# A change to a kernel

A Trainium2 kernel in Tile. Each change is traced through the code before it is run; then its result is given, and at the end why.

## The inputs

From the reference program:

~~~python
D_MODEL = 1024
BATCH = 1
SEQ = 512
DEPTH = 1
D_RNN = D_MODEL // 2
N_RNN_BLOCKS = 8
RNN_BLOCK = D_RNN // N_RNN_BLOCKS
CONV_WIDTH = 4
CONV_LEFT = 2
LRU_C = 8.0
N_ATTN_HEADS = 8
HEAD_DIM = 64
D_ATTN = N_ATTN_HEADS * HEAD_DIM
DILATED_PATTERNS = ((128, 1), (512, 4), (2048, 16))
Q_BLOCK = 128
N_BUCKETS = 32
MAX_DISTANCE = 1024
D_MIX = D_RNN + D_ATTN
D_IN = 2 * D_RNN + 3 * D_ATTN
D_FF = 4 * D_MODEL
EPS = 1e-6
NEG_INF = -1e30
kernel_name = "hybrid_rglru_dilated_attn_block"
_drawn_inputs = setup_inputs
def setup_inputs(seed: int = 0) -> dict:
    key = jax.random.key(seed)
    ks = jax.random.split(key, 24)
    f32 = jnp.float32
    def nrm(k, shape, s):
        return jax.random.normal(k, shape, f32) * s
    def gain(k, shape):
        return 1.0 + 0.02 * jax.random.normal(k, shape, f32)
    def lam(k):
        u = jax.random.uniform(k, (DEPTH, D_RNN), f32, minval=0.9, maxval=0.999)
        s = u ** (1.0 / LRU_C)
        return jnp.log(s) - jnp.log1p(-s)
    return {
        "x": jax.random.normal(ks[0], (BATCH, SEQ, D_MODEL), f32),
        "attn_norm_g": gain(ks[1], (DEPTH, D_MODEL)),
        "w_in": nrm(ks[2], (DEPTH, D_MODEL, D_IN), D_MODEL ** -0.5),
        "conv_w": nrm(ks[3], (DEPTH, CONV_WIDTH, D_RNN), CONV_WIDTH ** -0.5),
        "conv_b": nrm(ks[4], (DEPTH, D_RNN), 0.01),
        "lru_wa_fwd": nrm(ks[5], (DEPTH, N_RNN_BLOCKS, RNN_BLOCK, RNN_BLOCK), RNN_BLOCK ** -0.5),
        "lru_ba_fwd": nrm(ks[6], (DEPTH, D_RNN), 0.01),
        "lru_wx_fwd": nrm(ks[7], (DEPTH, N_RNN_BLOCKS, RNN_BLOCK, RNN_BLOCK), RNN_BLOCK ** -0.5),
        "lru_bx_fwd": nrm(ks[8], (DEPTH, D_RNN), 0.01),
        "lru_lam_fwd": lam(ks[9]),
        "lru_wa_bwd": nrm(ks[10], (DEPTH, N_RNN_BLOCKS, RNN_BLOCK, RNN_BLOCK), RNN_BLOCK ** -0.5),
        "lru_ba_bwd": nrm(ks[11], (DEPTH, D_RNN), 0.01),
        "lru_wx_bwd": nrm(ks[12], (DEPTH, N_RNN_BLOCKS, RNN_BLOCK, RNN_BLOCK), RNN_BLOCK ** -0.5),
        "lru_bx_bwd": nrm(ks[13], (DEPTH, D_RNN), 0.01),
        "lru_lam_bwd": lam(ks[14]),
        "rel_bias": nrm(ks[15], (N_BUCKETS, N_ATTN_HEADS), 0.5),
        "norm_rnn_g": gain(ks[16], (DEPTH, D_RNN)),
        "norm_attn_g": gain(ks[17], (DEPTH, D_ATTN)),
        "w_out": nrm(ks[18], (DEPTH, D_MIX, D_MODEL), D_MIX ** -0.5),
        "mlp_norm_g": gain(ks[19], (DEPTH, D_MODEL)),
        "w_up": nrm(ks[20], (DEPTH, D_MODEL, D_FF), D_MODEL ** -0.5),
        "w_down": nrm(ks[21], (DEPTH, D_FF, D_MODEL), D_FF ** -0.5),
        "final_norm_g": gain(ks[22], (D_MODEL,)),
    }
def setup_inputs(seed=0):
    import zlib
    import numpy as np
    out = dict(_drawn_inputs(seed))
    spreads = {}
    factors = {'lru_ba_fwd': 41.056,
     'lru_bx_fwd': 31.713,
     'lru_ba_bwd': 41.651,
     'lru_bx_bwd': 30.773,
     'norm_rnn_g': 74.933,
     'norm_attn_g': 79.315,
     'mlp_norm_g': 14.172,
     'final_norm_g': 22.615}
    for name, (base, spread) in spreads.items():
        noise = np.random.default_rng([zlib.crc32(name.encode()), seed]).standard_normal(out[name].shape)
        drawn = base * np.exp(spread * noise) if base else spread * noise
        out[name] = __import__('jax').numpy.asarray(drawn.astype(out[name].dtype))
    for name, factor in factors.items():
        out[name] = (out[name] * factor).astype(out[name].dtype)
    return out
~~~

## The kernel

This version passes the check below. Parts that the changes do not touch are left out, as marked.

~~~python
import math
from collections import deque
from contextlib import ExitStack
import numpy as np
import concourse.bass as bass
import concourse.tile as tile
from concourse import mybir
from concourse._compat import with_exitstack
from concourse.masks import make_identity
FT = mybir.dt.float32
FR = mybir.dt.float32r
AF = mybir.ActivationFunctionType
OP = mybir.AluOpType
P = 128
S = 512
D = 1024
KD = D // P
NH = 8
DH = 64
NBUCK = 32
MAXD = 1024
PATTERNS = ((128, 1), (512, 4), (2048, 16))
EPS = 1e-6
LRU_C = 8.0
NEG = -1e30
DFF = 4096
NF = DFF // P
HF = NF // 2
VEC = {}
_o = 0
for _n, _w in (("ag", 8), ("w0", 4), ("w1", 4), ("w2", 4), ("w3", 4), ("cb", 4),
               ("ba0", 4), ("bx0", 4), ("ba1", 4), ("bx1", 4), ("lam", 8),
               ("yg", 8), ("mg", 8)):
    VEC[_n] = _o
    _o += _w
NVEC = _o
def bias_onehot():
    rel = np.arange(-(S - 1), S)
    m = np.zeros(rel.shape, np.int64)
    for window, dil in PATTERNS:
        half = window // (2 * dil)
        m += (rel % dil == 0) & (np.abs(rel) <= half * dil)
    nb = NBUCK // 2
    me = nb // 2
    n = np.abs(rel)
    nf = np.maximum(n, 1).astype(np.float32)
    large = me + (np.log(nf / np.float32(me)) / np.float32(math.log(MAXD / me))
                  * np.float32(nb - me)).astype(np.int32)
    large = np.minimum(large, nb - 1)
    bucket = np.where(rel > 0, nb, 0) + np.where(n < me, n, large)
    oh = np.zeros((NBUCK + 1, 2 * S), np.float32)
    oh[NBUCK, :] = NEG
    idx = np.arange(rel.size)
    keep = m > 0
    oh[bucket[keep], idx[keep]] = 1.0
    oh[NBUCK, idx[keep]] = np.log(m[keep].astype(np.float64)).astype(np.float32)
    return oh
@with_exitstack
def hybrid_kernel(ctx: ExitStack, tc, xT, xn, w_in, w_v, w_out, w_up, w_dn, gates, vecs, rel, onehot, fg, out):
    nc = tc.nc
    consts = ctx.enter_context(tc.tile_pool(name="consts", bufs=1))
    big = ctx.enter_context(tc.tile_pool(name="big", bufs=1))
    stream = ctx.enter_context(tc.tile_pool(name="stream", bufs=3))
# ... lines 64 to 69 stand in the diff
    lastact = {}
    def queue_after(ins, key):
        for prev in lastact.get(key, []):
            tc.add_manual_dep(ins.ins if hasattr(ins, "ins") else ins, (prev.ins if hasattr(prev, "ins") else prev).name,
                              mybir.DependencyInfo(mybir.DependencyClass.NoSync, mybir.DependencyReason.DATA),
                              reason="one activation table at a time")
    def g_(name, dt=FT, shape=(P, S)):
        return work.tile(list(shape), dt, name=name, tag="g", bufs=NG)
    def small(name, w):
        return work.tile([P, w], FT, name=name, tag="sm%d" % w, bufs=8)
    def ps_(name, tag):
        return psum.tile([P, S], FT, name=name, tag=tag, bufs={"pj": 4, "gs": 2, "et": 2}[tag])
    def f(t):
        return t.bitcast(FT)
    vt = consts.tile([P, NVEC], FT, name="vt")
    nc.scalar.dma_start(vt, vecs)
    def vec(n, i):
        return vt[:, VEC[n] + i:VEC[n] + i + 1]
    ones = consts.tile([P, P], FT, name="ones")
    nc.vector.memset(ones, 1.0)
    epsb = consts.tile([P, 1], FT, name="epsb")
    nc.vector.memset(epsb, EPS)
    ident = consts.tile([P, P], FT, name="ident")
    make_identity(nc, ident)
    mhalf = consts.tile([P, 4], FT, name="mhalf")
    nc.gpsimd.memset(mhalf, -0.5)
    warm = consts.tile([P, 1], FT, name="warm")
    act(warm, epsb, AF.Exp)
    pwarm = ps_("pwarm", "et")
    for _ in range(6):
        nc.tensor.matmul(pwarm[:, :P], lhsT=ones, rhs=ones, start=True, stop=True)
    def softplus_consts():
        lam = vt[:, VEC["lam"]:VEC["lam"] + 8]
        e8 = small("e8", 8)
        stt(e8, lam, -1.0, lam, op0=OP.mult, op1=OP.max)
        act(e8, e8, AF.Exp, scale=-1.0)
        z = small("z8", 8)
        nc.vector.tensor_scalar(z, e8, 2.0, None, op0=OP.add)
        nc.vector.reciprocal(z, z)
        nc.vector.tensor_tensor(z, z, e8, op=OP.mult)
        z2 = small("z28", 8)
        nc.vector.tensor_tensor(z2, z, z, op=OP.mult)
        pl = small("pl8", 8)
        nc.vector.tensor_scalar(pl, z2, 1.0 / 19, None, op0=OP.mult)
        for c in (17, 15, 13, 11, 9, 7, 5, 3):
            stt(pl, pl, 1.0 / c, z2, op0=OP.add, op1=OP.mult)
        stt(pl, pl, 1.0, z, op0=OP.add, op1=OP.mult)
        sp = small("sp8", 8)
        nc.vector.tensor_scalar(sp, lam, -1.0, 0.0, op0=OP.mult, op1=OP.max)
        stt(sp, pl, 2.0, sp, op0=OP.mult, op1=OP.add)
        cneg = consts.tile([P, 8], FT, name="cneg")
        nc.vector.tensor_scalar(cneg, sp, -LRU_C, None, op0=OP.mult)
        chalf = consts.tile([P, 8], FT, name="chalf")
        nc.vector.tensor_scalar(chalf, sp, 0.5 * LRU_C, None, op0=OP.mult)
# ... lines 124 to 133 stand in the diff
    for h in range(2):
        for c in range(4):
            chunks.append(w_out[h, c])
    for h in range(2):
        for ff in range(HF):
            chunks.append(w_up[h * HF + ff])
# ... lines 140 to 146 stand in the diff
        r = stream.tile([P, 1024], FT, name="wraw", tag="wraw", bufs=3)
        nc.sync.dma_start(r, chunks[i])
        raws[i] = r
    def emit_conv(i):
        r = raws.pop(i)
# ... lines 152 to 163 stand in the diff
            emit_dma(st["dma"])
            st["dma"] += 1
        while st["cv"] < min(len(chunks), i + 4):
            emit_conv(st["cv"])
            st["cv"] += 1
    def mm3(o, a, b, first, last):
        nc.tensor.matmul(o, lhsT=a[0], rhs=b[0], start=first, stop=False)
        nc.tensor.matmul(o, lhsT=a[0], rhs=b[1], start=False, stop=False)
        nc.tensor.matmul(o, lhsT=a[1], rhs=b[0], start=False, stop=last)
    h_hi = big.tile([P, KD, S], FR, name="h_hi", tag="bigA")
    h_lo = big.tile([P, KD, S], FR, name="h_lo", tag="bigB")
    xs = [g_("xk") for _ in range(KD)]
    r0 = stream.tile([P, 1024], FT, name="wraw", tag="wraw", bufs=3)
    r1 = stream.tile([P, 1024], FT, name="wraw", tag="wraw", bufs=3)
    def ldx(k):
        nc.sync.dma_start(xs[k], xT[k])
    def ldw(r, c, lo, hi):
        nc.sync.dma_start(r[:, lo * P:hi * P], chunks[c][:, lo * P:hi * P])
    w0 = tuple(stream.tile([P, 1024], FR, name="w" + n, tag="w" + n, bufs=4) for n in ("hi", "lo"))
    w1 = tuple(stream.tile([P, 1024], FR, name="w" + n, tag="w" + n, bufs=4) for n in ("hi", "lo"))
    splits[0], splits[1] = w0, w1
    st["dma"] = 2
    st["cv"] = 2
    def cvw(w, r, lo, hi):
        sl = slice(lo * P, hi * P)
        act(w[0][:, sl], r[:, sl], AF.Copy)
        nc.vector.tensor_tensor(w[1][:, sl], r[:, sl], f(w[0])[:, sl], op=OP.subtract)
    def cvx(k):
        act(h_hi[:, k, :], xs[k], AF.Copy, scale=vec("ag", k))
        stt(h_lo[:, k, :], xs[k], vec("ag", k), f(h_hi)[:, k, :], op0=OP.mult, op1=OP.subtract)
    ssn_ = [consts.tile([P, 4], FT, name="ssn_%d" % n) for n in range(2)]
    def sumsq(tt, n):
        t = g_("xnat")
        nc.sync.dma_start(t, xn[tt, n])
        act(t, t, AF.Square, accum_out=ssn_[n][:, tt:tt + 1])
    ldx(0)
    ldw(r0, 0, 0, 2)
    ldw(r1, 1, 0, 2)
    ldx(1)
    ldw(r0, 0, 2, 4)
    ldx(2)
    ldw(r1, 1, 2, 4)
    ldx(3)
    ldw(r0, 0, 4, 8)
    ldx(4)
    ldw(r1, 1, 4, 8)
    ldx(5)
    ldx(6)
    ldx(7)
    cvx(0)
    cvw(w0, r0, 0, 2)
    cvw(w1, r1, 0, 2)
    cvx(1)
    cvw(w0, r0, 2, 4)
    cvx(2)
    cvw(w1, r1, 2, 4)
    cvx(3)
    cvw(w0, r0, 4, 8)
    cvx(4)
    cvw(w1, r1, 4, 8)
    cvx(5)
    cvx(6)
    cvx(7)
    for tt in range(4):
        for n in range(2):
            sumsq(tt, n)
    def hk(k):
        return (h_hi[:, k, :], h_lo[:, k, :])
    def wk(c, k):
        hi, lo = splits[c]
        return (hi[:, k * P:(k + 1) * P], lo[:, k * P:(k + 1) * P])
    pa, pb = ps_("pxr", "pj"), ps_("pxr", "pj")
    for k in range(KD):
        mm3(pa, wk(0, k), hk(k), k == 0, k == KD - 1)
        mm3(pb, wk(1, k), hk(k), k == 0, k == KD - 1)
    def fan(t, c, n, w):
        base = t[:, c:c + 1]
        return bass.AP(tensor=base.tensor, offset=base.offset, ap=[base.ap[0]] + ([[1, n]] if n > 1 else []) + [[0, w]])
    def rows_of(cols, tag):
        pr = ps_("prow", tag)
        for tt in range(4):
            nc.tensor.transpose(pr[:, tt * P:(tt + 1) * P], cols(tt), ident)
        return pr
    def rstd_cols(ssc, n):
        v = small("rv", 4)
        nc.vector.tensor_scalar(v, ssc, 1.0 / n, EPS, op0=OP.mult, op1=OP.add)
        r = consts.tile([P, 4], FT, name="rcol_%d" % st["rc"])
        st["rc"] += 1
        nc.gpsimd.tensor_tensor(r, v, mhalf, op=OP.pow)
        return r
    def row_tile(cols, tag):
        pr = rows_of(lambda tt: fan(cols, tt, 1, P), tag)
        r = g_("rrow")
        act(r, pr, AF.Copy)
        return r
    def col_sums(ss, tag):
        pc = ps_("pcs", tag)
        for tt in range(4):
            nc.tensor.matmul(pc[:, tt:tt + 1], lhsT=ss[:, tt * P:(tt + 1) * P], rhs=ones[:, 0:1], start=True, stop=True)
        return pc[:, 0:4]
    pump(1)
# ... lines 265 to 271 stand in the diff
    for i in range(2):
        nc.scalar.dma_start(oht[i], onehot[:, i * S:(i + 1) * S])
    nbd = dram.tile([NH, 2 * S], FT, name="nbd")
    def bias_prep():
        for i in range(2):
            pbz = ps_("pbias", "et")
            nc.tensor.matmul(pbz[0:NH, :], lhsT=relt, rhs=oht[i], start=True, stop=True)
            nbs = g_("nbs", shape=(NH, S))
            act(nbs, pbz[0:NH, :], AF.Copy, scale=-1.0)
            nc.scalar.dma_start(nbd[:, i * S:(i + 1) * S], nbs)
    tws = {}
    def load_tw(h):
        t = work.tile([P, 896], FT, name="tw", tag="tw", bufs=4)
        ap = bass.AP(tensor=nbd.tensor, offset=nbd.offset + h * 2 * S, ap=[[1, P], [1, 896]])
        nc.sync.dma_start(t, ap)
        tws[h] = t
    xc, xch, xcl, gt = {}, {}, {}, {}
    gwt, gact = {}, {}
    def gate_weights(t):
        raw = g_("gwr")
        nc.sync.dma_start(raw, gates[t])
        hi, lo = g_("gwh", FR), g_("gwl", FR)
        act(hi, raw, AF.Copy)
        nc.gpsimd.tensor_tensor(lo, raw, f(hi), op=OP.subtract)
        gwt[t] = (hi, lo)
    def conv(t, pp):
        xr = g_("xr")
        nc.vector.tensor_tensor(xr, pp, rstd, op=OP.mult)
        c = g_("xc")
        act(c, xr, AF.Identity, scale=vec("w2", t), bias=vec("cb", t))
        stt(c[:, 2:], xr[:, :S - 2], vec("w0", t), c[:, 2:], op0=OP.mult, op1=OP.add)
        stt(c[:, 1:], xr[:, :S - 1], vec("w1", t), c[:, 1:], op0=OP.mult, op1=OP.add)
        stt(c[:, :S - 1], xr[:, 1:], vec("w3", t), c[:, :S - 1], op0=OP.mult, op1=OP.add)
        h, l = g_("xch", FR), g_("xcl", FR)
# ... lines 306 to 322 stand in the diff
            r = gact[t, 2 * d]
            a = g_("la")
            i1 = act(a, r, AF.Exp, scale=cneg[:, d * 4 + t:d * 4 + t + 1])
            queue_after(i1, "sig")
            i2 = act(r, r, AF.Tanh, scale=chalf[:, d * 4 + t:d * 4 + t + 1])
            lastact.setdefault("exp", []).extend([i1, i2])
            lru_a[t, d] = a
    def lru_sqrt(t):
        for d in range(2):
            i1 = act(gact[t, 2 * d], gact[t, 2 * d], AF.Sqrt)
            queue_after(i1, "exp")
            lastact.setdefault("sqrt", []).append(i1)
    def lru_gelu(t):
# ... lines 336 to 357 stand in the diff
        q = g_("ysq")
        act(q, y, AF.Square)
        if half in ssy:
            nc.vector.tensor_tensor(ssy[half], ssy[half], q, op=OP.add)
        else:
            ssy[half] = q
    def y_split(k, y):
        hi, lo = g_("yh", FR), g_("yl", FR)
        act(hi, y, AF.Copy, scale=vec("yg", k))
# ... lines 367 to 468 stand in the diff
            mn = small("mn", 1)
            nc.vector.tensor_tensor_reduce(t, pss[e], tws[h][:, c0:c0 + S], 1.0, 3.0e38, OP.add, OP.min, mn)
            i1 = act(t, t, AF.Exp, scale=-1.0, bias=mn, accum_out=zs[p][:, 2 * qt + e:2 * qt + e + 1])
            queue_after(i1, "gelu")
            lastact.setdefault("att", []).append(i1)
            en[h].append(t)
        if qt == 3:
            del qs[p], ks[p], tws[2 * p], tws[2 * p + 1]
    def att_t(h, jt):
# ... lines 478 to 519 stand in the diff
        def mk(k):
            def run():
                if k == 0:
                    pump(c)
                    o["p"] = ps_("pqk", tag)
                mm3(o["p"], wk(c, k), hk(k), k == 0, k == KD - 1)
                if k == KD - 1:
                    (k_evac if is_k else q_evac)(p, o["p"])
# ... lines 528 to 534 stand in the diff
        return hi[:, sl], lo[:, sl]
    def wo_thunks(half, c2):
        c = C_WO + half * 4 + c2
        o = {}
        def mk(j, k):
            def run():
                if k == 0:
                    if j == 0:
                        pump(c)
                    o["p"] = ps_("pwo", "pj")
                mm3(o["p"], wok(c, j, k), ycat[half * 4 + k], k == 0, k == 3)
                if k == 3:
                    cc = 2 * c2 + j
# ... lines 548 to 579 stand in the diff
                x1[cc] = xt[:, cc, :]
# ... lines 581 to 602 stand in the diff
            pump(c)
            pw[cc] = ps_("pwo", tags[cc])
        mm3(pw[cc], wok(c, cc % 2, k), ycat[4 + k], k == 0, k == 3)
    def wo_evac(cc):
        t = g_("wot")
        nc.vector.tensor_tensor(t, pw[cc], rr[1], op=OP.mult)
# ... lines 609 to 623 stand in the diff
    fgt = [g_("fgt") for _ in range(2)]
    for n in range(2):
        nc.sync.dma_start(fgt[n], bass.AP(tensor=fg.tensor, offset=fg.offset + n * S, ap=[[0, P], [1, S]]))
    x1n, ssn = {}, {}
    for tt in range(4):
        for n in range(2):
            x1n[tt, n] = None
    r2 = {}
    def x1_transpose(tt, n):
        pt = ps_("pxt", "gs")
        for j in range(4):
            nc.tensor.transpose(pt[:, j * P:(j + 1) * P], x1[4 * n + j][:, tt * P:(tt + 1) * P], ident)
        t = g_("x1n")
        act(t, pt, AF.Copy)
        x1n[tt, n] = t
        s = small("ssn", 1)
        scr = g_("scr")
        act(scr, t, AF.Square, accum_out=s)
        ssn[tt, n] = s
        if n == 1:
            r = consts.tile([P, 1], FT, name="r2_%d" % tt)
            nc.vector.tensor_tensor(r, ssn[tt, 0], s, op=OP.add)
            nc.vector.tensor_scalar(r, r, 1.0 / D, EPS, op0=OP.mult, op1=OP.add)
            nc.vector.reciprocal(r, r)
            r2[tt] = r
    amat = {}
    def h2k(k):
        return (h2h[:, k, :], h2l[:, k, :])
    def up_evac(ff, p):
        r = g_("relu")
        act(r, p, AF.Relu)
        nc.vector.tensor_tensor(r, r, r, op=OP.mult)
        hi, lo = g_("ah", FR), g_("al", FR)
        act(hi, r, AF.Copy)
        nc.vector.tensor_tensor(lo, r, f(hi), op=OP.subtract)
        amat[ff] = (hi, lo)
    sso = {}
    def fin_half(tt, n):
        s = small("sso", 1)
        scr = g_("scr")
        act(scr, x1n[tt, n], AF.Square, accum_out=s)
        sso[tt, n] = s
    def fin(tt):
        r = small("rf", 1)
        nc.vector.tensor_tensor(r, sso[tt, 0], sso[tt, 1], op=OP.add)
        act(r, r, AF.Sqrt, scale=1.0 / D, bias=epsb)
        nc.vector.reciprocal(r, r)
        for n in range(2):
            o = g_("ot")
            stt(o, x1n[tt, n], r, fgt[n], op0=OP.mult, op1=OP.mult)
            nc.sync.dma_start(out[tt * P:(tt + 1) * P, n * S:(n + 1) * S], o)
    for half in range(2):
        c0 = C_UP + half * 32
        start = 0
        if half == 0:
            pump(c0)
            pu = [ps_("pu", "pj"), ps_("pu", "pj")]
            for i in range(2):
                pump(c0 + i)
                for k in range(7):
                    mm3(pu[i], wk(c0 + i, k), h2k(k), k == 0, False)
            for i in range(2):
                mm3(pu[i], wk(c0 + i, 7), h2k(7), False, True)
                up_evac(i, pu[i])
            start = 2
        for ff in range(start, HF):
            pump(c0 + ff)
            p = ps_("pu", "pj")
            for k in range(KD):
                mm3(p, wk(c0 + ff, k), h2k(k), k == 0, k == KD - 1)
            up_evac(ff, p)
            if half == 0 and 2 <= ff < 10:
                x1_transpose((ff - 2) // 2, ff % 2)
        for n in range(2):
            dtag = ("gs", "gs", "et", "et") if n == 0 else ("pj",) * 4
            pd = [ps_("pd", dtag[tt]) for tt in range(4)]
            def dmm(kk, tt):
                hi, lo = splits[c0 + HF + n * 8 + kk // 2]
                sl = slice((kk % 2) * S, (kk % 2 + 1) * S)
                ts = slice(tt * P, (tt + 1) * P)
                ah, al = amat[kk]
                mm3(pd[tt], (ah[:, ts], al[:, ts]), (hi[:, sl], lo[:, sl]), kk == 0, kk == HF - 1)
            def devac(tt):
                stt(x1n[tt, n], pd[tt], r2[tt], x1n[tt, n], op0=OP.mult, op1=OP.add)
# ... lines 708 to 712 left out
            for kk in range(HF - ntail):
                if kk % 2 == 0:
                    pump(c0 + HF + n * 8 + kk // 2)
                for tt in range(4):
                    dmm(kk, tt)
            for kk in range(HF - ntail, HF, 2):
                pump(c0 + HF + n * 8 + kk // 2)
# ... lines 720 to 723 left out
def kernel(**inputs):
# ... lines 725 to 732 left out
    arrs["xT"] = cont(a["x"][0].T.reshape(KD, P, S))
    arrs["xn"] = cont(a["x"][0].reshape(4, P, 2, S).transpose(0, 2, 1, 3))
    wi = a["w_in"][0]
    arrs["w_in"] = cont(wi[:, :2048].reshape(KD, P, 16, P).transpose(2, 1, 0, 3).reshape(16, P, 1024))
    arrs["w_v"] = cont(wi[:, 2048:].reshape(4, 2, P, S).transpose(0, 2, 1, 3).reshape(4, P, 1024))
    arrs["w_out"] = cont(a["w_out"][0].reshape(2, 4, P, 4, 2, P).transpose(0, 3, 2, 4, 1, 5).reshape(2, 4, P, 1024))
    arrs["w_up"] = cont(a["w_up"][0].reshape(KD, P, NF, P).transpose(2, 1, 0, 3).reshape(NF, P, 1024))
    arrs["w_dn"] = cont(a["w_down"][0].reshape(2, 8, 2, P, 2, S).transpose(0, 4, 1, 3, 2, 5).reshape(2, 2, 8, P, 1024))
    g = np.zeros((4, P, 4, P), np.float32)
    for m, n in enumerate(("lru_wa_fwd", "lru_wx_fwd", "lru_wa_bwd", "lru_wx_bwd")):
        w = a[n][0].reshape(4, 2, DH, DH)
        for b in range(2):
            g[:, b * DH:(b + 1) * DH, m, b * DH:(b + 1) * DH] = w[:, b]
    arrs["gates"] = g.reshape(4, P, 4 * P)
    v = {"ag": a["attn_norm_g"][0], "cb": a["conv_b"][0],
         "ba0": a["lru_ba_fwd"][0], "bx0": a["lru_bx_fwd"][0],
         "ba1": a["lru_ba_bwd"][0], "bx1": a["lru_bx_bwd"][0],
# ... lines 750 to 755 left out
    arrs["rel"] = cont(np.concatenate([a["rel_bias"], np.ones((1, NH), np.float32)], axis=0))
# ... lines 757 to 760 left out
    for n, arr in arrs.items():
        feed["in_%s_dram" % n] = arr
        args.append(nc.dram_tensor("in_%s_dram" % n, arr.shape, mybir.dt.from_np(arr.dtype),
                                   kind="ExternalInput").ap())
    args.append(nc.dram_tensor("out_0_dram", (S, D), FT, kind="ExternalOutput").ap())
# ... lines 766 to 768 left out
    return r.results[0]["out_0_dram"].reshape(1, S, D)
~~~

## The check

Each version is built for the chip and then run in the instruction-level simulator with its race detector on. The run must end, and the outputs must be finite and agree with the reference within bounds. A version can fail by a data race, a semaphore race, a deadlock, NaN or inf, wrong values, a read of memory that it has not written, or a refusal by the build. The simulator fills memory that was never written with NaN and refuses most reads of bytes that still belong to an earlier tile. Tile gives a tile its slot at its first write; tiles of one tag take their slots in the order in which the code first writes them, while other ready work may be reordered; a deadlock over slots is found when the kernel is built.

## Change 1, to the kernel above

~~~diff
--- before.py
+++ after.py
@@ -64,6 +64,7 @@
     work = ctx.enter_context(tc.tile_pool(name="work", bufs=1))
     dram = ctx.enter_context(tc.tile_pool(name="dram", bufs=1, space=bass.MemoryType.DRAM))
     psum = ctx.enter_context(tc.tile_pool(name="psum", bufs=1, space=bass.MemoryType.PSUM))
+    ctx.enter_context(tc.manual_schedule(engines={nc.tensor.engine}))
     act = nc.scalar.activation
     stt = nc.vector.scalar_tensor_tensor
     NG = 49
@@ -124,10 +125,12 @@
         return cneg, chalf
     cneg, chalf = softplus_consts()
     chunks = []
-    for ct in range(8):
+    for ct in range(4):
         chunks.append(w_in[ct])
     for kp in range(4):
         chunks.append(w_v[kp])
+    for ct in range(4, 8):
+        chunks.append(w_in[ct])
     for p in range(4):
         chunks.append(w_in[8 + p])
         chunks.append(w_in[12 + p])
@@ -140,7 +143,7 @@
         for n in range(2):
             for kk in range(HF // 2):
                 chunks.append(w_dn[h, n, kk])
-    C_V, C_QK, C_WO, C_UP = 8, 12, 20, 28
+    C_V, C_G, C_QK, C_WO, C_UP = 4, 8, 12, 20, 28
     raws, splits = {}, {}
     st = {"dma": 0, "cv": 0, "rc": 0}
     def emit_dma(i):
@@ -152,12 +155,7 @@
         hi = stream.tile([P, 1024], FR, name="whi", tag="whi", bufs=4)
         lo = stream.tile([P, 1024], FR, name="wlo", tag="wlo", bufs=4)
         act(hi, r, AF.Copy)
-        if i < C_WO + 3:
-            for hf in range(2):
-                sl = slice(hf * S, (hf + 1) * S)
-                nc.gpsimd.tensor_tensor(lo[:, sl], r[:, sl], f(hi)[:, sl], op=OP.subtract)
-        else:
-            nc.vector.tensor_tensor(lo, r, f(hi), op=OP.subtract)
+        nc.vector.tensor_tensor(lo, r, f(hi), op=OP.subtract)
         splits[i] = (hi, lo)
     def pump(i):
         while st["dma"] < min(len(chunks), i + 4):
@@ -265,7 +263,6 @@
     ssx = small("ssx", 4)
     nc.vector.tensor_tensor(ssx, ssn_[0], ssn_[1], op=OP.add)
     rcol = rstd_cols(ssx, D)
-    rstd = row_tile(rcol, "et")
     relt = consts.tile([NBUCK + 1, NH], FT, name="relt")
     nc.scalar.dma_start(relt, rel)
     oht = [work.tile([NBUCK + 1, S], FT, name="oht", tag="g", bufs=NG) for _ in range(2)]
@@ -306,17 +303,18 @@
         act(h, c, AF.Copy)
         nc.vector.tensor_tensor(l, c, f(h), op=OP.subtract)
         xc[t], xch[t], xcl[t] = c, h, l
-    def lru_gates(t):
-        hi, lo = gwt.pop(t)
-        for m, n in enumerate(("ba0", "bx0", "ba1", "bx1")):
-            pg = ps_("pg", "gs")
-            sl = slice(m * P, (m + 1) * P)
-            mm3(pg, (hi[:, sl], lo[:, sl]), (xch[t], xcl[t]), True, True)
-            o = g_("ga")
-            lastact.setdefault("sig", []).append(act(o, pg, AF.Sigmoid, bias=vec(n, t)))
-            gact[t, m] = o
-        for m in (1, 3):
-            nc.vector.tensor_tensor(gact[t, m], gact[t, m], xc[t], op=OP.mult)
+    def lru_gate(t, m):
+        hi, lo = gwt[t]
+        pg = ps_("pg", "pj")
+        sl = slice(m * P, (m + 1) * P)
+        mm3(pg, (hi[:, sl], lo[:, sl]), (xch[t], xcl[t]), True, True)
+        o = g_("ga")
+        lastact.setdefault("sig", []).append(act(o, pg, AF.Sigmoid, bias=vec(("ba0", "bx0", "ba1", "bx1")[m], t)))
+        gact[t, m] = o
+        if m in (1, 3):
+            nc.vector.tensor_tensor(o, o, xc[t], op=OP.mult)
+        if m == 3:
+            del gwt[t], xc[t], xch[t], xcl[t]
     lru_a, lru_t = {}, {}
     def lru_exp(t):
         for d in range(2):
@@ -336,22 +334,36 @@
         i1 = act(gt[t], gt[t], AF.Gelu_apprx_tanh)
         queue_after(i1, "sqrt")
         lastact.setdefault("gelu", []).append(i1)
-    hsum = {}
-    def lru_scan(t):
+    def scan_ops(t):
         hs = []
-        for d in range(2):
-            r = gact.pop((t, 2 * d))
-            ix = gact.pop((t, 2 * d + 1))
-            a = lru_a.pop((t, d))
-            stt(r, a, 1.0, r, op0=OP.add, op1=OP.mult)
-            nc.vector.tensor_tensor(ix, ix, r, op=OP.mult)
-            if d == 0:
-                nc.vector.tensor_tensor_scan(r, a, ix, 0.0, op0=OP.mult, op1=OP.add)
-            else:
-                nc.vector.tensor_tensor_scan(r[:, ::-1], a[:, ::-1], ix[:, ::-1], 0.0, op0=OP.mult, op1=OP.add)
-            hs.append(r)
-        nc.vector.tensor_tensor(hs[0], hs[0], hs[1], op=OP.add)
-        hsum[t] = hs[0]
+        def one(d):
+            def pre():
+                r, ix, a = gact[t, 2 * d], gact.pop((t, 2 * d + 1)), lru_a[t, d]
+                stt(r, a, 1.0, r, op0=OP.add, op1=OP.mult)
+                nc.vector.tensor_tensor(ix, ix, r, op=OP.mult)
+                hs.append(ix)
+            def run():
+                r, ix, a = gact.pop((t, 2 * d)), hs.pop(), lru_a.pop((t, d))
+                if d == 0:
+                    nc.vector.tensor_tensor_scan(r, a, ix, 0.0, op0=OP.mult, op1=OP.add)
+                else:
+                    nc.vector.tensor_tensor_scan(r[:, ::-1], a[:, ::-1], ix[:, ::-1], 0.0, op0=OP.mult, op1=OP.add)
+                hs.append(r)
+            return [pre, run]
+        def both():
+            g = gt.pop(t)
+            nc.vector.tensor_tensor(hs[0], hs[0], hs[1], op=OP.add)
+            nc.vector.tensor_tensor(g, g, hs[0], op=OP.mult)
+            y_sq(t, g, 0)
+            yrnn[t] = g
+        ops = one(0)
+        p1, r1 = one(1)
+        def pre1():
+            keep = hs.pop()
+            p1()
+            hs.append(keep)
+            hs[0], hs[1] = hs[1], hs[0]
+        return ops + [pre1, r1, both]
     ycat = {}
     ssy = {}
     def y_sq(k, y, half):
@@ -367,102 +379,99 @@
         stt(lo, y, vec("yg", k), f(hi), op0=OP.mult, op1=OP.subtract)
         ycat[k] = (hi, lo)
     yrnn = {}
-    def lru_out(t):
-        lru_scan(t)
-        g = gt.pop(t)
-        nc.vector.tensor_tensor(g, g, hsum.pop(t), op=OP.mult)
-        y_sq(t, g, 0)
-        yrnn[t] = g
-    def rnn_scaled():
-        r = row_tile(rstd_cols(col_sums(ssy[0], "gs"), S), "gs")
-        for t in range(4):
-            y = yrnn.pop(t)
-            nc.vector.tensor_tensor(y, y, r, op=OP.mult)
-            y_split(t, y)
-    def proj(c, tag):
-        pump(c)
-        p = ps_("pp", tag)
-        for k in range(KD):
-            mm3(p, wk(c, k), hk(k), k == 0, k == KD - 1)
-        return p
+    rr = {}
+    def rnn_rows():
+        rr[0] = row_tile(rstd_cols(col_sums(ssy[0], "et"), S), "et")
+    def rnn_scaled(t):
+        y = yrnn.pop(t)
+        nc.vector.tensor_tensor(y, y, rr[0], op=OP.mult)
+        y_split(t, y)
+    def proj_thunks(c, tag, done):
+        o = {}
+        def mk(k):
+            def run():
+                if k == 0:
+                    pump(c)
+                    o["p"] = ps_("pp", tag)
+                mm3(o["p"], wk(c, k), hk(k), k == 0, k == KD - 1)
+                if k == KD - 1:
+                    done(o["p"])
+            return run
+        return [mk(k) for k in range(KD)]
     def gate_evac(t, p):
         g = g_("gt")
         nc.vector.tensor_tensor(g, p, rstd, op=OP.mult)
         gt[t] = g
-    p2 = proj(2, "pj")
-    conv(0, pa)
-    gate_weights(0)
-    p3 = proj(3, "pj")
-    conv(1, pb)
-    conv(2, p2)
-    gate_weights(1)
-    p4 = proj(4, "pj")
-    conv(3, p3)
-    lru_gates(0)
-    gate_evac(0, p4)
-    gate_weights(2)
-    p5 = proj(5, "pj")
-    lru_gates(1)
-    gate_evac(1, p5)
-    gate_weights(3)
-    p6 = proj(6, "pj")
-    lru_gates(2)
-    gate_evac(2, p6)
-    p7 = proj(7, "pj")
-    lru_gates(3)
-    gate_evac(3, p7)
-    bias_prep()
-    pv = [ps_("pv", t) for t in ("pj", "pj", "et", "et")]
-    for kp in range(4):
-        pump(C_V + kp)
-        hi, lo = splits[C_V + kp]
-        for k2 in range(2):
-            k = 2 * kp + k2
-            sl = slice(k2 * S, (k2 + 1) * S)
-            for tt in range(4):
-                tsl = slice(tt * P, (tt + 1) * P)
-                mm3(pv[tt], (h_hi[:, k, tsl], h_lo[:, k, tsl]), (hi[:, sl], lo[:, sl]), k == 0, k == KD - 1)
-        if kp == 0:
+    def weave(main, sub, first, step):
+        for n, th in enumerate(main):
+            th()
+            if sub and n >= first and (n - first) % step == 0:
+                sub.popleft()()
+    pxr = {0: pa, 1: pb}
+    for t in (2, 3):
+        for th in proj_thunks(t, "pj", lambda p, t=t: pxr.__setitem__(t, p)):
+            th()
+    rstd = row_tile(rcol, "et")
+    for t in range(4):
+        gate_weights(t)
+    for t in range(4):
+        conv(t, pxr.pop(t))
+    subs = deque((lambda t=t, m=m: lru_gate(t, m)) for t in range(4) for m in range(4))
+    pv = {}
+    vtag = {0: "et", 2: "gs", 3: "gs", 1: "et"}
+    def v_thunk(k, tt):
+        def run():
+            c = C_V + k // 2
+            if tt == 0 and k % 2 == 0:
+                pump(c)
+            if k == 0:
+                pv[tt] = ps_("pv", vtag[tt])
+            hi, lo = splits[c]
+            sl = slice((k % 2) * S, (k % 2 + 1) * S)
+            tsl = slice(tt * P, (tt + 1) * P)
+            mm3(pv[tt], (h_hi[:, k, tsl], h_lo[:, k, tsl]), (hi[:, sl], lo[:, sl]), k == 0, k == KD - 1)
+        return run
+    weave([v_thunk(k, tt) for k in range(KD) for tt in (0, 2, 3, 1)], subs, 10, 2)
+    vs = big.tile([P, 4, S], FT, name="vs", tag="bigC")
+    for tt in range(4):
+        act(vs[:, tt, :], pv[tt], AF.Copy, scale=rcol[:, tt:tt + 1])
+    def exps(t):
+        def run():
+            lru_exp(t)
+        return run
+    for t in range(4):
+        weave(proj_thunks(C_G + t, "pj", lambda p, t=t: gate_evac(t, p)), subs, 1, 2)
+        if t == 0:
+            while subs:
+                subs.popleft()()
+            bias_prep()
+            load_tw(0)
+            load_tw(1)
+        if t == 1:
             lru_exp(0)
             lru_exp(1)
-        elif kp == 1:
+        if t == 2:
             lru_exp(2)
             lru_exp(3)
-    vs = big.tile([P, 4, NH // 2, 4, DH], FR, name="vs", tag="bigC")
-    for tt in range(4):
-        sc = rcol[:, tt:tt + 1]
-        pvr = pv[tt].rearrange("p (h e d) -> p h e d", h=NH // 2, e=2)
-        for e in range(2):
-            hs = 3 * e
-            ls = 1 + e
-            act(vs[:, tt, :, hs, :], pvr[:, :, e, :], AF.Copy, scale=sc)
-            stt(vs[:, tt, :, ls, :], pvr[:, :, e, :], sc, f(vs)[:, tt, :, hs, :], op0=OP.mult, op1=OP.subtract)
     qs, ks = {}, {}
-    def split(t, name):
-        hi, lo = g_(name + "h", FR), g_(name + "l", FR)
-        act(hi, t, AF.Copy)
-        nc.vector.tensor_tensor(lo, t, f(hi), op=OP.subtract)
-        return hi, lo
     def q_evac(p, pp):
         t = g_("qraw")
         stt(t[:, ::-1], pp, -(DH ** -0.5), rstd, op0=OP.mult, op1=OP.mult)
-        qs[p] = split(t, "q")
+        qs[p] = t
     def k_evac(p, pp):
         t = g_("kraw")
         nc.vector.tensor_tensor(t, pp, rstd, op=OP.mult)
-        ks[p] = split(t, "k")
+        ks[p] = t
     et, en, zs = {}, {}, {}
     def att_s(p, qt):
         if qt == 0:
             en[2 * p], en[2 * p + 1] = [], []
             zs[p] = small("zz", 8)
         pss = [ps_("ps", "gs") for _ in range(2)]
-        (qh, ql), (kh, kl) = qs[p], ks[p]
         c0 = P * qt
-        for n, (a, b) in enumerate(((qh, kh), (qh, kl), (ql, kh))):
-            for e in range(2):
-                r = slice(64 * e, 64 * e + 64)
-                nc.tensor.matmul(pss[e], lhsT=a[r, c0:c0 + P], rhs=b[r, :], start=n == 0, stop=n == 2)
+        for e in range(2):
+            r = slice(64 * e, 64 * e + 64)
+            nc.tensor.matmul(pss[e], lhsT=qs[p][r, c0:c0 + P], rhs=ks[p][r, :], start=True, stop=True)
         for e in range(2):
             h = 2 * p + e
             t = g_("e")
@@ -478,42 +487,37 @@
         pt = ps_("pt", "et")
         for qt in range(4):
             nc.tensor.transpose(pt[:, qt * P:(qt + 1) * P], en[h][qt][:, jt * P:(jt + 1) * P], ident)
-        hi, lo = g_("eth", FR), g_("etl", FR)
-        act(hi, pt, AF.Copy)
-        nc.vector.tensor_tensor(lo, pt, f(hi), op=OP.subtract)
-        et[h, jt] = (hi, lo)
+        t = g_("ett")
+        act(t, pt, AF.Copy)
+        et[h, jt] = t
         if jt == 3:
             del en[h]
-    pav, ypair = {}, {}
-    def att_av(h, jt):
-        e, p = h % 2, h // 2
-        if jt == 0:
-            pav[h] = ps_("pav", "pj")
-        stn = vs[:, jt, p, 2 * e:2 * e + 2, :].rearrange("p s d -> p (s d)")
-        hi, lo = et.pop((h, jt))
-        nc.tensor.matmul(pav[h], lhsT=stn, rhs=hi, start=jt == 0, stop=False)
-        nc.tensor.matmul(pav[h], lhsT=stn, rhs=lo, start=False, stop=jt == 3)
-        if jt == 3:
-            pp = pav.pop(h)
-            if e == 0:
-                ypair[p] = g_("yu")
-            y = ypair[p]
-            a = slice(64 * e, 64 * e + 64)
-            b = slice(64 - 64 * e, 128 - 64 * e)
-            tmp = g_("avt")
-            act(tmp[a, :], pp[b, :], AF.Copy)
-            nc.vector.tensor_tensor(y[a, :], pp[a, :], tmp[a, :], op=OP.add)
-            if e == 1:
-                rz = small("rz", 8)
-                nc.vector.reciprocal(rz, zs.pop(p))
-                rzb = g_("rzb")
-                nc.vector.tensor_copy(rzb, fan(rz, 0, 8, DH))
-                pr = rows_of(lambda tt: rzb[:, tt * P:(tt + 1) * P], "et")
-                yu = ypair.pop(p)
-                y = g_("yp")
-                nc.vector.tensor_tensor(y[:, ::-1], pr, yu, op=OP.mult)
-                y_sq(4 + p, y, 1)
-                y_split(4 + p, y)
+    pav, zrow, rzbs = {}, {}, {}
+    def att_z(p):
+        rz = small("rz", 8)
+        nc.vector.reciprocal(rz, zs.pop(p))
+        rzb = g_("rzb")
+        nc.vector.tensor_copy(rzb, fan(rz, 0, 8, DH))
+        rzbs[p] = rzb
+    def att_r(p):
+        rzb = rzbs.pop(p)
+        pr = rows_of(lambda tt: rzb[:, tt * P:(tt + 1) * P], "et")
+        zrow[p] = g_("zrow")
+        act(zrow[p], pr, AF.Copy)
+    def att_av(p, jts):
+        if 0 in jts:
+            pav[p] = ps_("pav", "pj")
+        for jt in jts:
+            for e in range(2):
+                a = slice(64 * e, 64 * e + 64)
+                h = 2 * p + e
+                nc.tensor.matmul(pav[p][a, :], lhsT=vs[:, jt, h * DH:(h + 1) * DH], rhs=et.pop((h, jt)),
+                                 start=jt == 0, stop=jt == 3)
+        if 3 in jts:
+            y = g_("yp")
+            nc.vector.tensor_tensor(y[:, ::-1], pav.pop(p), zrow.pop(p), op=OP.mult)
+            y_split(4 + p, y)
+            y_sq(4 + p, y, 1)
     def q_thunks(p, is_k, tag="pj"):
         c = C_QK + 2 * p + is_k
         o = {}
@@ -528,7 +532,6 @@
             return run
         return [mk(k) for k in range(KD)]
     x1 = {}
-    rr = {}
     def wok(c, j, k):
         hi, lo = splits[c]
         sl = slice((j * 4 + k) * P, (j * 4 + k + 1) * P)
@@ -548,32 +551,34 @@
                     nc.vector.tensor_tensor(x1[cc], x1[cc], o["p"], op=OP.add)
             return run
         return [mk(j, k) for j in range(2) for k in range(4)]
+    side = deque()
+    def aside(n):
+        for _ in range(n):
+            if side:
+                side.popleft()()
+    for t in range(4):
+        lru_sqrt(t)
     for th in q_thunks(0, 0):
         th()
     for t in range(4):
-        lru_sqrt(t)
-    for th in q_thunks(0, 1):
+        lru_gelu(t)
+        side.extend(scan_ops(t))
+    for n, th in enumerate(q_thunks(0, 1)):
         th()
-    for t in range(4):
-        lru_gelu(t)
-    load_tw(0)
-    load_tw(1)
-    for th in q_thunks(1, 0):
-        th()
+        if n in (2, 5):
+            aside(1)
     fillers = deque()
     def fill(n):
         for _ in range(n):
             if fillers:
                 fillers.popleft()()
-    fill_plan = {0: [q_thunks(1, 1)], 1: [q_thunks(2, 0), q_thunks(2, 1)], 2: [q_thunks(3, 0), q_thunks(3, 1)],
+    fill_plan = {0: [q_thunks(1, 0), q_thunks(1, 1)], 1: [q_thunks(2, 0), q_thunks(2, 1)],
+                 2: [q_thunks(3, 0), q_thunks(3, 1)],
                  3: [wo_thunks(0, 0), wo_thunks(0, 1)], 4: [wo_thunks(0, 2), wo_thunks(0, 3)]}
     for i in range(5):
         for l in fill_plan[i]:
             fillers.extend(l)
-        if i < 4:
-            lru_out(i)
         if i == 3:
-            rnn_scaled()
             xt = big.tile([P, KD, S], FT, name="xt", tag="bigA")
             nc.sync.dma_start(xt, xT.rearrange("k p s -> p k s"))
             for cc in range(KD):
@@ -581,22 +586,38 @@
         for u in range(4):
             if i < 4:
                 att_s(i, u)
-                if u == 1 and i < 3:
+                if u == 0 and i < 3:
                     load_tw(2 * i + 2)
-                if u == 3 and i < 3:
+                if u == 2 and i < 3:
                     load_tw(2 * i + 3)
-            fill(2)
+                if i < 2 or (i == 2 and u < 2):
+                    aside(2)
+            if u == 2 and i >= 1:
+                att_av(i - 1, (0, 1))
+            if u == 0 and i >= 2:
+                att_av(i - 2, (2, 3))
+            if i == 2 and u == 3:
+                rnn_rows()
+                for t in range(4):
+                    rnn_scaled(t)
+            fill(1 if i else 2)
             if i >= 1:
-                for e in range(2):
-                    att_t(2 * i - 2 + e, u)
-                    fill(1)
-                for e in range(2):
-                    att_av(2 * i - 2 + e, u)
+                att_t(2 * i - 2, u)
+                fill(2)
+                att_t(2 * i - 1, u)
+                if u == 0:
+                    att_z(i - 1)
+                if u == 1:
+                    att_r(i - 1)
+                fill(1)
+            else:
+                fill(2)
         fill(16)
+    assert not side and not fillers
     h2h = big.tile([P, KD, S], FR, name="h2h", tag="bigB")
     h2l = big.tile([P, KD, S], FR, name="h2l", tag="bigC")
     pw = {}
-    tags = ["pj", "pj", "pj", "pj", "gs", "gs", "et", "et"]
+    tags = ["gs", "gs", "pj", "pj", "pj", "pj", "et", "et"]
     def wo_b(cc, k):
         c = C_WO + 4 + cc // 2
         if k == 0:
@@ -609,15 +630,24 @@
         nc.vector.tensor_tensor(x1[cc], x1[cc], t, op=OP.add)
         act(h2h[:, cc, :], x1[cc], AF.Copy, scale=vec("mg", cc))
         stt(h2l[:, cc, :], x1[cc], vec("mg", cc), f(h2h)[:, cc, :], op0=OP.mult, op1=OP.subtract)
-    for cc in range(3):
+    wo_b(0, 0)
+    wo_b(0, 1)
+    att_av(3, (2, 3))
+    wo_b(0, 2)
+    for cc in (1, 2):
         for k in range(3):
             wo_b(cc, k)
+    cs = col_sums(ssy[1], "et")
+    rc1 = rstd_cols(cs, S)
+    for k in range(3):
+        wo_b(3, k)
     for cc in range(3):
         wo_b(cc, 3)
-    rr[1] = row_tile(rstd_cols(col_sums(ssy[1], "et"), S), "et")
-    for cc in range(3):
+    rr[1] = row_tile(rc1, "et")
+    wo_b(3, 3)
+    for cc in range(4):
         wo_evac(cc)
-    for cc in range(3, 8):
+    for cc in range(4, 8):
         for k in range(4):
             wo_b(cc, k)
         wo_evac(cc)
~~~

### Trace

1. Hunks in order.
 - Setup: `tc.manual_schedule(engines={nc.tensor.engine})` puts TensorE in code order.
 - Chunks: order becomes w_in 0-3, w_v 0-3, w_in 4-7, with `C_V, C_G, C_QK = 4, 8, 12`.
 - `emit_conv`: the low half is always made on VectorE.
 - `rstd` moves after projections 2 and 3.
 - `lru_gates` becomes `lru_gate(t, m)`, PSUM tag "pj".
 - `lru_scan`/`lru_out` become five closures per t.
 - `rnn_scaled` is split, and `rr` is created earlier.
 - Projections become thunks woven with gates; V accumulates in et, gs, gs, et.
 - `vs`, q, k and e-transposes become single FT tiles.
 - `att_av` takes a head pair and writes two partition halves of one bank; `att_z` and `att_r` make `zrow`.
 - The main loop, `load_tw` points, `wo_b` tags and the tail order change.

2. Chunk indices. Chunks 0..3 are w_in[0..3], 4..7 are w_v, 8..11 are w_in[4..7]. `v_thunk` uses `C_V + k // 2` = 4..7 and gates use `C_G + t` = 8..11. There are still 12 before `C_QK`. The numbering agrees.

3. Do the four whi/wlo slots suffice in code order? `pump(i)` converts up to i+3, so chunk i+3 needs the slot of i-1. `pump(1)` makes chunk 4 after the pa/pb loop ends chunk 0. `pump(3)` makes 6 in slot 2, after projection 2. In V, tt order is (0, 2, 3, 1), so `tt == 0 and k % 2 == 0` fires first in each pair: at k=2, `pump(5)` makes chunk 8 over chunk 4, whose eight uses are emitted. At t=3, `pump(11)` makes 14 over 10, finished.

4. The tail is different: `wo_b(2, 0)` calls `pump(25)`, which makes chunk 28 over 24, still to be read by `wo_b(0, 3)` and `wo_b(1, 3)`. Can this lock? The conversion runs on ScalarE and VectorE, where other ready work may pass. TensorE's next instructions read chunks 24 and 25 plus ycat; none reads 28 before `wo_b(1, 3)`. That matmul needs ycat[7], split by `att_av(3, (2, 3))`, which uses tag g, not whi. The conversion simply waits and then proceeds.

5. PSUM slots under fixed TensorE order. pj: pa, pb and projections 2 and 3 fill four; `rows_of` for `rstd` uses et, so `conv` can drain all four. Then each pg plus one projection fit. V takes both et and both gs, and they are drained by the four `act(vs...)` before `bias_prep` takes et. In the loop pj holds one pav and one projection, with wo tiles sequential. In the tail cc 0,1 take gs; cc 2..5 take pj, pav[3] being drained first; `col_sums` and `row_tile` use et, then cc 6,7 take it. Every request follows a traced drain.

6. Weave counts. `subs` holds 16. V has 32 thunks, popped at n=10,12,...,30: 11. Projection t=0 pops at 1,3,5,7: 4, and `while subs` takes the last. `lru_exp(0)` comes at t=1, so all sigmoids exist for `queue_after(i1, "sig")`. At m=3 the product with `xc[t]` precedes the `del`. Activation edges then run sig, exp, sqrt, gelu, att, always backward in code, so by themselves they form no cycle.

7. The scan closures share `hs`. pre: [ix0]. run: [r0]. `pre1`: keep r0, p1 gives [ix1], append gives [ix1, r0], swap gives [r0, ix1]. r1 pops ix1 and appends: [r0, r1]. `both` adds those. Correct. Twenty closures exist; calls are 2 in `q_thunks(0, 1)`, 8 at i=0, 8 at i=1, then 2 at i=2 u=0, which reaches 20. `rnn_rows` comes at i=2 u=3, so `yrnn` and `ssy[0]` are full.

8. Fillers. i=0: 2+2 per u is 16. i=1..4: 1+2+1 per u is 16. Each plan holds 16 thunks. wo_thunks at i=3 read ycat[0..3], made at i=2 u=3. The assert holds.

9. Attention trips. i=1 u=0: `att_t(0,0)`, `att_t(1,0)`, `att_z(0)`; zs[0] was filled by `att_s(0, 3)`. u=1: `att_r(0)`. u=2: `att_av(0, (0, 1))` pops et for jt 0,1, both made. i=2 u=0: `att_av(0, (2, 3))` pops jt 2,3, made at i=1. Last: i=4 u=2 runs pair 3 (0,1), and the tail runs (2,3) after u=3. `zrow[p]` precedes its pop. tw: heads 0-3 live in i=0; head 4 at i=1 u=0 takes the slot last read by `att_s(0, 3)`.

10. Is the half-bank accumulation legal? `pav[p][a, :]` has partitions 0-63 or 64-127 with lhsT [128, 64]. The Trainium skill's PSUM page states that `first_mm` clears bits per bank and 32-partition quadrant, and groups in different quadrants of one bank are independent; so starts at jt=0 for e=0 and e=1 do not disturb each other. Its TensorE page allows column tiles at start partition 64. Both matmuls span K=128, so no distinct row tiles share the bank. `att_s` uses two row halves, but into separate banks. Operands are FT on both sides, as in the passing `pbias` matmul with N=512.

11. Values. `vs[:, jt, h*DH:(h+1)*DH]` is the natural w_v column order. Output row 64e+d matches `rzb`, where zs column 2*qt+e repeats over 64. Query reversal is undone by `y[:, ::-1]`. Single FT products replace hi/lo splits without losing precision.

12. h2l shares bigC with vs, and `big.tile` for h2l now precedes `att_av(3, (2, 3))`, which still reads vs. Is the slot taken early? It is given at the first write, in `wo_evac(0)`, after those reads are traced. The xt tile reuses h_hi only after the q thunks of i=2.

13. Tag g, 49 slots. Before gates: rstd 1, oht 2, gate weights 8, conv 12 = 23. Adding 16 gates gives at most 39. After exps: 16+8+4+1 = 29, plus q/k 2. At i=0 e adds 8 and next q/k 2, while two t's release about 11. At i=2 and 3, e is 16, transposes at most 8, ycat 8 to 12, and a few others: about 40. It fits.

14. Names: `rstd` is bound before `conv` runs; `rr[0]` and `rr[1]` are set before use; `exps` is unused. The hidden lines do not involve the removed names as far as printed.

15. Forecast: no fault is found. The riskiest access is h2l over vs, closed by the first write in `wo_evac(0)` following `att_av(3, (2, 3))`. Remaining doubt lies in slot pressure under the fixed TensorE order and in the half-bank fp32 matmul. A pass is expected.

Verdict before the run: it passes the check (chance of passing: 80 in 100).

### Result

The version passed the check. It also gave the right result on a Trainium2 chip.

## Why change 1 passed

A near version deadlocked:

~~~text
DeadlockException: Deadlock detected!
Tile xt_1498 (needed by I-1499, InstDMACopy from kernel.py::581) is waiting for a slot of tag 'bigA' of pool 'big' (bufs=1); all of that tag's slots are held by h_hi_123.
Tile whi_439 (needed by I-441, InstActivation from kernel.py::155) is waiting for a slot of tag 'whi' (without tag= or offset=, a tile's tag is its name) of pool 'stream' (bufs=4); all of that tag's slots are held by whi_271, whi_290, whi_321, whi_435.
[cut]
~~~

From that version to this one:

~~~diff
--- before.py
+++ after.py
@@ -126,8 +126,10 @@
     cneg, chalf = softplus_consts()
     chunks = []
-    for ct in range(8):
+    for ct in range(4):
         chunks.append(w_in[ct])
     for kp in range(4):
         chunks.append(w_v[kp])
+    for ct in range(4, 8):
+        chunks.append(w_in[ct])
     for p in range(4):
         chunks.append(w_in[8 + p])
@@ -142,5 +144,5 @@
             for kk in range(HF // 2):
                 chunks.append(w_dn[h, n, kk])
-    C_V, C_QK, C_WO, C_UP = 8, 12, 20, 28
+    C_V, C_G, C_QK, C_WO, C_UP = 4, 8, 12, 20, 28
     raws, splits = {}, {}
     st = {"dma": 0, "cv": 0, "rc": 0}
@@ -439,5 +441,5 @@
         return run
     for t in range(4):
-        weave(proj_thunks(4 + t, "pj", lambda p, t=t: gate_evac(t, p)), subs, 1, 2)
+        weave(proj_thunks(C_G + t, "pj", lambda p, t=t: gate_evac(t, p)), subs, 1, 2)
         if t == 0:
             while subs:
~~~

The tightest place is the ring of four `whi`/`wlo` slots. `pump(i)` converts through chunk i+3, and, where the chunks are used up in list order, chunk i+3 reuses the slot of chunk i-1; under the fixed order no matmul that reads chunk i+3 may stand before the last reads of all four chunks i-1 to i+2, which would then hold all four slots. Here V is emitted before the gate projections. The list puts `w_v[kp]` at 4 to 7 and `w_in[4]` to `w_in[7]` at 8 to 11, with `C_V, C_G, C_QK, C_WO, C_UP = 4, 8, 12, 20, 28`. When `pump(5)` makes chunk 8, all eight uses of chunk 4 are already emitted.

The near version kept `w_in[0]` to `w_in[7]` at 0 to 7 and w_v at 8 to 11. After `pump(3)`, chunks through 6 were converted. V then called `pump(8)`: chunk 7 took the slot of 3, and chunk 8 needed the slot of 4. Chunks 4 to 7 are read only by `proj_thunks(4 + t, ...)`, placed after V in TensorE's fixed order, while V waits for chunk 8. The message shows `whi_439` waiting with all four slots held; these are likely chunk 8 and chunks 4 to 7. `xt_1498` waiting on `h_hi_123` likely follows from those stuck projections. The rule comes from the code and the message. In the kernel before the change, projections 4 to 7 preceded V, matching its list.

The trace in hindsight. Step 3 decided it: it ran the ring and closed chunk 8 over chunk 4 with the right counts, the very place where the near version locked. Step 2 checked the matching indices.

Recounted: 11 + 4 + 1 gates, 2 + 8 + 8 + 2 = 20 scan closures, 16 fillers per trip, 23 and 29 g slots. Step 15 named h2l over vs as the riskiest access; that access is sound, but the near run points to the weight ring instead. Step 13's "about 40" is an estimate.

The pass settles slot pressure under the fixed TensorE order, including step 4's tail. The chip's right result settles the half-bank fp32 matmul for this run.

To carry over. When a change moves matmul phases against a prefetched chunk list under a fixed TensorE order, compare list order with consumption order, and check that the chunk whose slot each conversion reuses has its last read emitted, or does not hold up the reads that free it.
